# A change to a kernel

A Trainium2 kernel in raw Bass. Each change is traced through the code before it is run; then its result is given, and at the end why.

## The inputs

From the reference program:

~~~python
D_MODEL = 1024
BATCH = 1
SEQ = 256
DEPTH = 1
CHUNK = 64
D_MIX = D_MODEL
D_SSM = D_MIX // 2
SSM_GROUP = 16
N_SSM_GROUPS = D_SSM // SSM_GROUP
SSM_STATE = 64
D_ATT = D_MIX - D_SSM
HEAD_DIM = 64
N_HEADS = D_ATT // HEAD_DIM
Q_BLOCK = 128
N_EXPERTS = 64
TOP_K = 8
N_EXPERT_GROUPS = 8
TOPK_GROUPS = 4
D_EXPERT = 256
D_SHARED = 256
ROUTED_SCALE = 2.5
TOKEN_BLOCK = 128
EPS = 1e-6
DT_MIN = 1e-3
DT_MAX = 1e-1
LAMBDA_RE_MAX = -1e-4
kernel_name = "hymba_s5_stickbreak_moe_block"
_drawn_inputs = setup_inputs
def setup_inputs(seed: int = 0) -> dict:
    key = jax.random.key(seed)
    ks = jax.random.split(key, 32)
    f32 = jnp.float32
    L, G, P, H = DEPTH, N_SSM_GROUPS, SSM_STATE, SSM_GROUP
    nrm = lambda k, shape, s: jax.random.normal(k, shape, f32) * s
    gain = lambda k, shape: 1.0 + 0.01 * jax.random.normal(k, shape, f32)
    d_in = D_SSM + 3 * D_ATT
    return {
        "x": jax.random.normal(ks[0], (BATCH, SEQ, D_MODEL), f32),
        "g_mix": gain(ks[1], (L, D_MODEL)),
        "w_in": nrm(ks[2], (L, D_MODEL, d_in), D_MODEL ** -0.5),
        "lam_re": -0.5 + 0.01 * jax.random.normal(ks[3], (L, G, P), f32),
        "lam_im": jnp.pi * jnp.arange(P, dtype=f32)[None, None, :]
                  + 0.01 * jax.random.normal(ks[4], (L, G, P), f32),
        "b_re": nrm(ks[5], (L, G, P, H), (2.0 * H) ** -0.5),
        "b_im": nrm(ks[6], (L, G, P, H), (2.0 * H) ** -0.5),
        "c_re": nrm(ks[7], (L, G, H, P), (2.0 * P) ** -0.5),
        "c_im": nrm(ks[8], (L, G, H, P), (2.0 * P) ** -0.5),
        "d_skip": jax.random.normal(ks[9], (L, D_SSM), f32),
        "log_step": jax.random.uniform(ks[10], (L, G), f32, math.log(DT_MIN), math.log(DT_MAX)),
        "w_glu": nrm(ks[11], (L, D_SSM, D_SSM), D_SSM ** -0.5),
        "b_glu": nrm(ks[12], (L, D_SSM), 0.01),
        "g_q": gain(ks[13], (L, HEAD_DIM)),
        "g_k": gain(ks[14], (L, HEAD_DIM)),
        "g_out_ssm": gain(ks[15], (L, D_SSM)),
        "g_out_att": gain(ks[16], (L, D_ATT)),
        "w_out": nrm(ks[17], (L, D_MIX, D_MODEL), D_MIX ** -0.5),
        "g_ffn": gain(ks[18], (L, D_MODEL)),
        "w_router": nrm(ks[19], (L, D_MODEL, N_EXPERTS), D_MODEL ** -0.5),
        "router_bias": nrm(ks[20], (L, N_EXPERTS), 0.01),
        "e_w1": nrm(ks[21], (L, N_EXPERTS, D_MODEL, D_EXPERT), D_MODEL ** -0.5),
        "e_w3": nrm(ks[22], (L, N_EXPERTS, D_MODEL, D_EXPERT), D_MODEL ** -0.5),
        "e_w2": nrm(ks[23], (L, N_EXPERTS, D_EXPERT, D_MODEL), D_EXPERT ** -0.5),
        "s_w1": nrm(ks[24], (L, D_MODEL, D_SHARED), D_MODEL ** -0.5),
        "s_w3": nrm(ks[25], (L, D_MODEL, D_SHARED), D_MODEL ** -0.5),
        "s_w2": nrm(ks[26], (L, D_SHARED, D_MODEL), D_SHARED ** -0.5),
    }
def setup_inputs(seed=0):
    import zlib
    import numpy as np
    out = dict(_drawn_inputs(seed))
    spreads = {}
    factors = {}
    for name, (base, spread) in spreads.items():
        noise = np.random.default_rng([zlib.crc32(name.encode()), seed]).standard_normal(out[name].shape)
        drawn = base * np.exp(spread * noise) if base else spread * noise
        out[name] = __import__('jax').numpy.asarray(drawn.astype(out[name].dtype))
    for name, factor in factors.items():
        out[name] = (out[name] * factor).astype(out[name].dtype)
    return out
~~~

## The kernel

This version passes the check below. Parts that the changes do not touch are left out, as marked.

~~~python
from contextlib import ExitStack
import numpy as np
import concourse.bass as bass
from concourse import mybir
FP32 = mybir.dt.float32
BF16 = mybir.dt.bfloat16
I32 = mybir.dt.int32
ALU = mybir.AluOpType
ACT = mybir.ActivationFunctionType
AX = mybir.AxisListType
D = 1024
T = 256
DS = 512
KT = D // 128
# ... lines 15 to 19 left out
E, TOPK, NG, GE, TOPG = 64, 8, 8, 8, 4
F = 256
SLOTS = 32
EB = 4
# ... lines 24 to 30 left out
assert MAX_EXTRA % EB == 0 and MAX_EXTRA >= 2 * (T // 2 * TOPK // (SLOTS + 1)) + N_SMALL
# ... lines 32 to 35 left out
COLS = N_FIXED + RANKED
# ... lines 37 to 60 left out
ROUTED_SCALE = 2.5
# ... lines 62 to 75 left out
def build(nc, I, out):
    ctx = ExitStack()
    with ctx:
# ... lines 79 to 91 left out
        ident = sb("ident", 128)
        small = sb("small", 480)
        ps = [ctx.enter_context(nc.psum_tensor(f"bank{i}", [128, 512], FP32)) for i in range(8)]
# ... lines 95 to 163 left out
        Pm = rx(EB * SLOTS).bitcast(BF16).rearrange("p (a e s) -> p a e s", a=2, e=EB)
        PG = rx(2 * EB * SLOTS).rearrange("p (a e s) -> p a e s", a=2, e=EB)
# ... lines 166 to 189 left out
        def rooms_of(before, loads, table, home, end=None):
            if end is not None:
                again = set(sum(table is AT13 and END13[:end] or table is AT2 and END2[:end] or (), ()))
                return [loads + (times(table, s) + LOADS_BEHIND - N_FIRST + 1) if s in home else times(table, s) + (s in again)
                        for s in (END13 if table is AT13 else END2)[end]], (END13 if table is AT13 else END2)[end]
            it = 0 if before is None else before + 1
# ... lines 196 to 203 left out
        scores, biased, mask, gate_r = (two(rt(2 * E)) for _ in range(4))
        sel_repl = rt(2 * 2 * E)
        sel, repl = two(sel_repl[:, 0:2 * E]), two(sel_repl[:, 2 * E:4 * E])
        P0 = sel_repl.rearrange("p (a e s) -> p a e s", a=2, e=EB)
# ... lines 208 to 213 left out
        mask_b = rt(E).bitcast(BF16).rearrange("p (a e) -> p a e", a=2)
        tri_b = rt(64).bitcast(BF16)
        ones_b = rt(64).bitcast(BF16)
# ... lines 217 to 232 left out
        iota = sm(SLOTS)
        gate = rx(2 * COLS).rearrange("p (a e) -> p a e", a=2)
        pos = rx(2 * COLS).rearrange("p (a e) -> p a e", a=2)
        n_before, n_loads = sm(1).bitcast(I32), sm(1).bitcast(I32)
        gsum = sm(2)
        pgT = rx(5 * 128)[0:E].rearrange("p (w t) -> p w t", w=5)
# ... lines 239 to 248 left out
        tot = sorting[:, 384:384 + E]
# ... lines 250 to 253 left out
        names = """x_in nat_in params_in d_in bc_in wq_lo wq_hi wk_in wv_in wo_in glu_in last13_in last13_third_in sh_in pair_in fifth_in part_in up_part wr_in bias_in
        rsx_ready
        consts_ready masks_ready parts_copied angles_ready s5_ready zeroth ones_ready ssx_ready xC_ready xT_ready lb_ready PW_ready turns_ready
# ... lines 257 to 261 left out
        opa_done oa_added ops_done h_ready h_part ssh_ready rsh_ready hs_ready hT_done hT_act hT_dve rest_ready parts_ready lg_done scores_ready mask_ready pos_done slots_ready pgT_done pgT_evac selx_ready
        extra_done route_ready P_ready PG_ready slots_copied rx_ready cnt_done first_done dve_chain pool_chain sh_up sh_silu sh_act sh_T sh_actT acc_added
# ... lines 264 to 266 left out
        S = {n: sem(n) for n in names}
# ... lines 268 to 283 left out
        def _(sp):
            sp.dma_start(first_in[:, :], I["first"]).then_inc(S["params_in"], 16)
            wi = I["w_in"].rearrange("n p (k c) -> n p k c", k=KT)
            for n in range(KT // 2):
                ks = slice(2 * n, 2 * n + 2)
                if n == 2:
                    sp.dma_start(bc_in, I["bc"]).then_inc(S["bc_in"], 16)
                sp.dma_start(w_in[:, 0, ks], wi[0, :, ks]).then_inc(wu_in[n], 16)
# ... lines 292 to 309 left out
            sp.dma_start(sh_room, I["s_w13"][0]).then_inc(S["sh_in"], 16)
            sp.dma_start(room13[4][:, 2048:4096], w13v[EB + 1, :, 2048:4096]).then_inc(S["pair_in"], 16)
            sp.dma_start(sh2, I["s_w2"].rearrange("o (p j) n -> (o p) j n", j=2)).then_inc(S["sh_in"], 16)
# ... lines 313 to 316 left out
            def load_batch(experts_of, before):
                for p in range(NPAIR):
                    sp.wait_ge(S["up_done"], before * NPAIR + (p + 1))
                    for e in (2 * p, 2 * p + 1):
                        load13(HOME13[e], experts_of[e])
                sp.wait_ge(S["down_done"], before * 2 + 2)
# ... lines 323 to 375 left out
            sp.dma_start(bias_bc, I["router_bias"].to_broadcast([128, E])).then_inc(S["bias_in"], 16)
# ... lines 377 to 408 left out
            sp.dma_start(sh_room, I["s_w13"][1]).then_inc(S["sh_in"], 16)
# ... lines 410 to 536 left out
            with sp.Fori(N_FIRST, x_before + 1) as before:
                load_batch(listed(before * EB + (EB + PLAIN_AT - FIRST_PLAIN * EB)), before)
# ... lines 539 to 547 left out
        def _(pool):
# ... lines 549 to 553 left out
            step(nc.gpsimd.memset(ident[:, :], 0.0))
            nc.gpsimd.affine_select(out=ident[:, :], in_=ident[:, :], compare_op=ALU.not_equal, fill=1.0,
                                    base=0, pattern=[[-1, 128]], channel_multiplier=1).then_inc(S["consts_ready"], 1)
            step(nc.gpsimd.memset(negtri[:, :], -1.0))
            nc.gpsimd.affine_select(out=negtri[:, :], in_=negtri[:, :], compare_op=ALU.is_ge, fill=0.0,
                                    base=0, pattern=[[-1, 128]], channel_multiplier=1).then_inc(S["consts_ready"], 1)
            nc.gpsimd.iota(iota, pattern=[[1, SLOTS]], base=1, channel_multiplier=0,
                           allow_small_or_imprecise_dtypes=True).then_inc(S["consts_ready"], 1)
# ... lines 562 to 572 left out
            for have in (1, 2, 4):
                by = [PW[i][:, have:have + 1, :].to_broadcast([128, have, PR]) for i in range(2)]
# ... lines 575 to 580 left out
            step(nc.gpsimd.tensor_copy(decay, rho.unsqueeze(2).to_broadcast([128, PR, C])))
            nc.gpsimd.memset(decay[:, :, 0:1], 0.0).then_inc(S["turns_ready"], 1)
            pool.wait_ge(S["d_in"], 16)
            step(nc.gpsimd.tensor_tensor(Kdiag, ident[0:H, 0:H].unsqueeze(1).to_broadcast([H, G, H]),
                                         dT[0:H, :].unsqueeze(2).to_broadcast([H, G, H]), ALU.mult))
# ... lines 586 to 599 left out
            step(nc.gpsimd.memset(tri_b, 1.0))
            nc.gpsimd.affine_select(out=tri_b, in_=tri_b, compare_op=ALU.is_gt, fill=0.0, base=0,
                                    pattern=[[1, 128]], channel_multiplier=-1).then_inc(S["masks_ready"], 1)
            nc.gpsimd.memset(ones_b, 1.0).then_inc(S["masks_ready"], 1)
# ... lines 604 to 606 left out
            def count_up(t, pattern, base):
                return nc.gpsimd.iota(t, pattern=pattern, base=base, channel_multiplier=0,
# ... lines 609 to 615 left out
            count_up(wide_offs, [[0, N_WIDE], [-SLOTS, 2]], 0)
            step(nc.gpsimd.memset(unranked[0:E, :], 0.0))
            nc.gpsimd.memset(unranked[0:N_FIXED, :], -1000.0)
            nc.gpsimd.iota(e_col, pattern=[[0, 1]], base=0, channel_multiplier=1,
                           allow_small_or_imprecise_dtypes=True).then_inc(S["rx_ready"], 1)
            pool.wait_ge(S["h_ready"], 2)
            nc.gpsimd.tensor_copy(ident_b, ident[:, :]).then_inc(S["masks_ready"], 1)
        @block.tensor
        def _(pe):
            def mm(out_, lhsT, rhs, start=True, stop=True, **kw):
                return nc.tensor.matmul(out_, lhsT, rhs, start=start, stop=stop, **kw)
# ... lines 627 to 637 left out
            def project_qk(n, a, ks=range(KT)):
                for k in ks:
# ... lines 640 to 646 left out
            def project_v(a, ks=range(KT)):
                for k in ks:
# ... lines 649 to 654 left out
            pe.wait_ge(S["consts_ready"], 1)
# ... lines 656 to 658 left out
            for n in range(8):
                if n >= 4:
                    pe.wait_ge(S["E_act"], n - 3)
                for m in range(4):
                    r, i = (4 * n + m) // 2, m % 2
                    last = nc.tensor.transpose(ps[(0, 1, 6, 7)[n % 4]][:, 128 * m:128 * m + 128],
                                               Et[i][:, 128 * r:128 * r + 128], ident[:, :])
# ... lines 666 to 678 left out
            for i in range(2):
                for r in range(4):
                    last = nc.tensor.transpose(ps[i][:, 128 * r:128 * r + 128], Vs[:, 256 * r + 128 * i:256 * r + 128 * i + 128], ident[:, :])
# ... lines 682 to 699 left out
            for i, n in enumerate((0, 2, 1, 3)):
                for m in range(2):
                    for a in range(2):
                        c0 = 512 * (n // 2) + 128 * (2 * (n % 2) + m)
                        last = nc.tensor.transpose(ps[2 + i][:, 256 * m + 128 * a:256 * m + 128 * a + 128],
                                                   qk[:, a, c0:c0 + 128], ident[:, :])
# ... lines 706 to 739 left out
            def s5_output_pair(n):
# ... lines 741 to 744 left out
                for w, st in enumerate((Sr, Si)):
# ... lines 746 to 762 left out
            pe.wait_ge(S["consts_ready"], 2)
# ... lines 764 to 794 left out
            def turn_y():
                pe.wait_ge(S["y5_gelu"], 2)
                for a in range(2):
                    for q in range(4):
                        j = 2 * q + a
                        last = nc.tensor.transpose(ps[a][:, 128 * q:128 * q + 128], ygel[:, 128 * j:128 * j + 128], ident[:, :])
# ... lines 801 to 815 left out
                    pe.wait_ge(S["sso_evac"], 1)
                for k in range(4):
                    last = mm(ps[n][:, :], mixT[:, k, 128 * a:128 * a + 128],
                              w_out[:, k, 512 * hf:512 * hf + 512], k == 0, k == 3)
                last.then_inc(S["ops_done"], 1)
                if a == 0 and hf == 0:
                    sums_of_squares(sqs, 0, 2)
            def turn_h(a):
                pe.wait_ge(S["h_ready"], a + 1)
                av = acc[:, D * a:D * a + D].rearrange("p (m k) -> p k m", k=KT)
# ... lines 826 to 837 stand in the diff
                if k == KT - 1:
                    last.then_inc(S["sh_up"], 1)
            def turn_even(a):
                pe.wait_ge(S["sh_act"], a + 1)
                nc.tensor.transpose(ps[2 + a][:, 0:128], act_s[a], ident[:, :]).then_inc(S["sh_T"], 1)
            project_state(0, 0)
            project_state(0, 1)
# ... lines 845 to 861 stand in the diff
            mm(ps[6][:, 0:2 * E], tri_b, mask_b)
            mm(ps[4][0:E, 0:1], mask_b[:, 0, :], ones_b[:, 0:1])
            mm(ps[4][0:E, 1:2], mask_b[:, 1, :], ones_b[:, 0:1])
            mm(ps[6][:, 192:192 + E], tri_b, mask_b[:, 1, :], True, False)
# ... lines 866 to 875 stand in the diff
                mm(ps[5][:, 509:510], ones_b[0:E, :], more_b[0:E, :]).then_inc(S["first_done"], 1)
            def list_items():
                pe.wait_ge(S["selx_ready"], 1)
                pe.wait_ge(S["pgT_evac"], 1)
                pe.wait_ge(S["rx_ready"], 1)
                for a in range(2):
                    mm(ps[4][:, RANKED * a:RANKED * a + RANKED], pgT[:, a, :], selx[0:E, :], True, False)
                    mm(ps[4][:, RANKED * a:RANKED * a + RANKED], ones_b[0:E, :], offs[0:E, :], False, True)
                    mm(ps[5][:, RANKED * a:RANKED * a + RANKED], pgT[:, 2 + a, :], selx[0:E, :])
                mm(ps[4][:, 2 * RANKED:2 * RANKED + N_SMALL], pgT[:, 4, :], selx[0:E, SMALL_AT:RANKED])
                mm(ps[5][0:1, 2 * RANKED:3 * RANKED], e_col[0:E, :], selx[0:E, :]).then_inc(S["extra_done"], 1)
            def gather_first(n):
                for k in (2 * n, 2 * n + 1):
                    o = ps[6 + n % 2][:, 256 * (k % 2):256 * (k % 2) + 256].rearrange("p (e a s) -> p a e s", e=EB, a=2)
                    for a in range(2):
                        last = mm(o[:, a], hs[:, a, k, :], P0[:, a])
                last.then_inc(S["gath_done"], 1)
            def gather_slices(n, small=False, sh=None):
                for k in (2 * n, 2 * n + 1):
                    o = ps[6 + n % 2][:, 256 * (k % 2):256 * (k % 2) + 256].rearrange("p (e a s) -> p a e s", e=EB, a=2)
                    if sh is not None:
# ... lines 897 to 903 left out
                                last = mm(ps[6 + n % 2][:, 256 * (k % 2):256 * (k % 2) + 128], parts[w][:, a, k, :], Pm[:, a],
                                          a == 0 and w == 0, a == 1 and w == 2)
                            else:
                                last = mm(o[:, a], parts[w][:, a, k, :], Pm[:, a], w == 0, w == 2)
                last.then_inc(S["gath_done"], 1)
            pe.wait_ge(S["P_ready"], 1)
            pe.wait_ge(S["hs_ready"], 2)
            gather_first(0)
            gather_first(1)
            pe.wait_ge(S["xa"], 1)
# ... lines 914 to 919 stand in the diff
                else:
                    pe.wait_ge(S["sh_actT"], 3)
                for k in ks:
                    last = mm(ps[1][:, 0:F], xTg[:, k, 128:256], sh13[:, k, :], k == 0, k == KT - 1)
                if k == KT - 1:
                    last.then_inc(S["sh_up"], 1)
            def shared_turn(a):
                pe.wait_ge(S["sh_act"], a + 3)
                nc.tensor.transpose(ps[1][:, 0:128], act_o[1][:, 0:128], ident[:, :]).then_inc(S["sh_T"], 1)
            def up(it, p, before, kind, loads=None):
                li, slots = rooms_of(before, loads, AT13, HOME13)
                w13, arrived, count = zip(*(weights13(li[2 * p + i], slots[2 * p + i]) for i in range(2)))
                for i in range(2):
                    pe.wait_ge(arrived[i], count[i])
                if isinstance(before, int) and before == 0 and p == 0:
                    pe.wait_ge(S["pair_in"], 32)
                if isinstance(before, int) and before == 0 and p == 1:
                    pe.wait_ge(S["fifth_in"], 32)
                    pe.wait_ge(S["part_in"], 16)
# ... lines 939 to 944 stand in the diff
                        e = 2 * p + i
                        if kind == "small":
                            rows, bank = slice(32 * e, 32 * e + 32), ps[0]
                        else:
                            rows, bank = slice(64 * i, 64 * i + 64), ps[p]
                        last = mm(bank[rows, :], xTg[:, k, 32 * e:32 * e + 32] if kind == "small" else xTg[:, k, 64 * e:64 * e + 64],
                                  w13[i][:, k, :], k == 0, k == KT - 1)
                    if before is None and p == 0 and k == KT // 2 - 1:
                        last.then_inc(S["up_part"], 1)
                last.then_inc(S["up_done"], 1)
            def up_all(it, before, loads=None, end=None):
                li, slots = rooms_of(before, loads, AT13, HOME13, end)
# ... lines 957 to 972 left out
            def turn(it, p, by=1):
                pe.wait_ge(S["act_ready"], it * NPAIR + (p + 1))
                av = act_o[p].rearrange("p (m j) -> p j m", j=2)
                for j in range(2):
                    last = nc.tensor.transpose(ps[p][:, 128 * j:128 * j + 128], av[:, j, :], ident[:, :])
                last.then_inc(S["t_done"], by)
            def down(it, a, before, kind, loads=None, end=None):
                li, slots = rooms_of(before, loads, AT2, HOME2, end)
# ... lines 981 to 985 left out
                for hf in range(2):
                    for j in range(2):
                        for e in range(EB):
                            if kind == "small":
                                t = actT[0][:, j, 32 * e:32 * e + 32]
                            else:
                                c0 = 64 * (e % 2) + SLOTS * a
                                t = actT[e // 2][:, j, c0:c0 + SLOTS]
# ... lines 994 to 996 left out
            def turn_slots(it, kind):
                pe.wait_ge(S["PG_ready"], it + 1)
                for a in range(2):
                    nc.tensor.transpose(ps[6 + a][:, 0:128], PG[:, a], ident[:, :]).then_inc(S["gt_done"], 1)
# ... lines 1001 to 1012 left out
            def down_and_combine_last(it, before, loads):
# ... lines 1014 to 1036 left out
            def batch(before, kind="plain", was="plain", then="plain", shared=False, loads=None, end=None, sh=None, next_sh=None):
                it = 0 if before is None else before + 1
# ... lines 1039 to 1041 left out
                if kind == "small":
                    combine(before, was, shared)
                    turn_slots(it, kind)
                    up_all(it, before, loads, end)
                else:
                    up(it, 0, before, kind, loads)
                    combine(before, was, shared)
                    turn_slots(it, kind)
                    up(it, 1, before, kind, loads)
                if kind != "small":
                    turn(it, 0)
                if sh is not None:
# ... lines 1054 to 1057 left out
                if then is not None:
                    pe.wait_ge(S["P_ready"], it + 2)
# ... lines 1060 to 1063 left out
                elif sh is None:
                    turn(it, 0, 2)
                if then is not None:
                    pe.wait_ge(S["xa"], it * 2 + 3)
                    gather_slices(2, small, next_sh)
                    pe.wait_ge(S["xd"], it * 2 + 3)
                    gather_slices(3, small, next_sh)
                if sh is not None:
                    shared_turn(sh)
                if then is None:
                    pe.wait_ge(S["acc_added"], before * 4 + 4)
                    down_and_combine_last(it, before, loads)
                    return
                for a in range(1 if kind == "small" else 2):
# ... lines 1078 to 1084 stand in the diff
                list_items()
                turn_slots(0, "plain")
                up(0, 1, None, "plain")
                turn(0, 0)
                pe.wait_ge(S["gm_act"], 1)
                pe.wait_ge(S["gm_dve"], 1)
                pe.wait_ge(S["P_ready"], 2)
                pe.wait_ge(S["parts_ready"], 1)
                gather_slices(0)
                gather_slices(1)
                turn(0, 1)
                pe.wait_ge(S["route_ready"], 1)
                pe.wait_ge(S["sh_actT"], 2)
                down(0, 0, None, "plain")
                pe.wait_ge(S["xa"], 3)
                gather_slices(2)
# ... lines 1101 to 1107 stand in the diff
                      FIRST_BATCHES[it + 1] if it + 1 < N_FIRST else "plain", sh=beside(it), next_sh=beside(it + 1))
            x_before = pe.value_load(n_before[0:1, :], min_val=N_NORMAL - 2, max_val=N_NORMAL - 2 + MAX_FULL)
            x_loads = pe.value_load(n_loads[0:1, :], min_val=N_NORMAL - 2 - LOADS_BEHIND,
                                    max_val=N_NORMAL - 2 - LOADS_BEHIND + MAX_FULL)
            with pe.Fori(N_FIRST - 1, x_before) as before:
                batch(before, loads=before - LOADS_BEHIND)
            batch(x_before, then="small", loads=x_loads)
            batch(x_before + 1, "small", then="small", shared=True, loads=x_loads + 1, end=0)
            batch(x_before + 2, "small", "small", None, loads=x_loads + 1, end=1)
        @block.scalar
        def _(act):
            def copy(out_, in_, scale=1.0):
                return nc.scalar.activation(out_, in_, ACT.Copy, scale=scale)
# ... lines 1121 to 1124 left out
            def scale_x(n):
                act.wait_ge(xT_in[n], 16)
                for k in (2 * n, 2 * n + 1):
                    copy(hnC[:, k, :], xT[:, k, :], scale=g_mix[:, k:k + 1]).then_inc(S["xC_ready"], 1)
# ... lines 1129 to 1139 left out
            for k in range(KT):
                copy(chunked(hnT[:, k, :]), hnC[:, k, :].rearrange("p (a q c) -> p a q c", a=2, q=4)).then_inc(S["xT_ready"], 1)
            act.wait_ge(S["s5_ready"], 1)
            act.wait_ge(S["ones_ready"], 1)
            copy(EtV[0][:, :, L - 1, :], Bbar[0])
            copy(EtV[1][:, :, L - 1, :], Bbar[1]).then_inc(S["zeroth"], 1)
            copy(GmV[0][:, :, 0, :], Ct[0])
            copy(GmV[1][:, :, 0, :], Ct[1], scale=-1.0).then_inc(S["zeroth"], 1)
            copy(Tm, ones_col.to_broadcast([128, G * 128]), scale=0.0).then_inc(S["zeroth"], 1)
            for i, (arrived, rows, square) in enumerate((("x_in", acc, reg_b), ("nat_in", x_nat, x_nat))):
# ... lines 1150 to 1167 left out
            for j in range(4):
                last = copy(rsx4[:, j:j + 1], tok_t[:, j:j + 1], scale=tok_y[:, j:j + 1])
            last.then_inc(S["rsx_ready"], 1)
            act.wait_ge(S["rsx_ready"], 1)
            def evac_u(a):
                act.wait_ge(S["u_done"], a + 1)
                copy(uvv[:, a], ps[a][:, :].rearrange("p (g h) -> p g h", g=G), scale=rsx[:, a:a + 1]).then_inc(S["u_evac"], 1)
            evac_u(0)
            evac_u(1)
            def evac_qk(n):
                for a in range(2):
# ... lines 1179 to 1181 left out
                    copy(qk[:, a, 512 * n:512 * n + 512], bank[:, :], scale=rs_nat[:, a:a + 1]).then_inc(S["qk_evac"], 1)
            def evac_v(a):
                act.wait_ge(S["v_done"], a + 1)
                copy(v[:, a, :], ps[6 + a][:, :], scale=rs_nat[:, a:a + 1]).then_inc(S["v_evac"], 1)
            evac_qk(0)
            for n in range(8):
                act.wait_ge(S["E_done"], n + 1)
                copy(Em[:, 512 * n:512 * n + 512], ps[(0, 1, 6, 7)[n % 4]][:, :]).then_inc(S["E_act"], 1)
            act.wait_ge(S["U_ready"], 1)
            for b in range(2):
                act.wait_ge(S["V_done"], b + 1)
                copy(Vs[:, 512 * b:512 * b + 512], ps[b][:, :]).then_inc(S["V_act"], 1)
            evac_qk(1)
            for half in range(2):
                act.wait_ge(S["K_done"], half + 1)
                for m in range(4):
                    copy(Kv[:, 2 * m + half:G:8, :],
                         ps[2 + 2 * half][32 * m:32 * m + H, :].rearrange("p (n x) -> p n x", n=4)).then_inc(S["K_evac"], 1)
            act.wait_ge(S["gq_ready"], 1)
            for i, n in enumerate((0, 2, 1, 3)):
# ... lines 1202 to 1204 left out
                copy(t[:, m:m + 2, :], ps[2 + i][:, :].rearrange("p (m t) -> p m t", m=2), scale=g).then_inc(S["qkT_act"], 1)
# ... lines 1206 to 1216 left out
            def evac_pv(m):
# ... lines 1218 to 1220 left out
                copy(mixT[:, 4 + m, :].rearrange("p (a q c) -> p a q c", a=2, q=4), src, scale=g_oa[:, m:m + 1]).then_inc(S["pv_act"], 1)
# ... lines 1222 to 1241 left out
            copy(mixV[:, 0], ps[0][:, :].rearrange("p (q m c) -> p q m c", q=4, m=4)).then_inc(S["yT_act"], 1)
# ... lines 1243 to 1246 left out
            def scale_h(a):
                act.wait_ge(S["rsh_ready"], a + 1)
                copy(hs[:, a], acc[:, D * a:D * a + D].rearrange("p (m k) -> p k m", k=KT), scale=rsh[:, a:a + 1]).then_inc(S["hs_ready"], 1)
            for a in range(2):
# ... lines 1251 to 1254 left out
                for k in range(4, KT):
                    last = copy(hT[:, k, 128 * a:128 * a + 128], ps[3 + 2 * a][:, 128 * (k - 4):128 * (k - 4) + 128],
                                scale=g_ffn[:, k:k + 1])
                last.then_inc(S["hT_act"], 1)
# ... lines 1259 to 1261 left out
            act.wait_ge(S["lg_done"], 2)
            for a in range(2):
                last = nc.scalar.activation(scores[:, a], ps[7][:, E * a:E * a + E], ACT.Sigmoid, scale=rsh[:, a:a + 1])
            last.then_inc(S["scores_ready"], 1)
            scale_h(1)
            act.wait_ge(S["hs_ready"], 2)
            copy(parts[0], hs).then_inc(S["parts_copied"], 1)
            def shared_silu(a):
                act.wait_ge(S["sh_up"], a + 3)
                nc.scalar.activation(silu_o[1][:, 0:128], ps[1][:, 0:128], ACT.Silu).then_inc(S["sh_silu"], 1)
# ... lines 1272 to 1280 stand in the diff
                for k in (4 * n, 4 * n + 1):
                    last = copy(xTg[:, k, 0:w], ps[6][:, 256 * (k % 2):256 * (k % 2) + w], scale=g_ffn[:, k:k + 1])
                last.then_inc(S["xa"], 1)
            def silu(it, p, by=1):
                act.wait_ge(S["up_done"], it * NPAIR + (p + by))
                nc.scalar.activation(silu_o[p], ps[p][:, 0:256], ACT.Silu).then_inc(S["silu_done"], by)
            def turned(it, p, by=1):
                act.wait_ge(S["t_done"], it * NPAIR + (p + 1))
                copy(actT[p], ps[p][:, 0:256].rearrange("p (j s) -> p j s", j=2)).then_inc(S["actT_ready"], by)
            def y_out(it, a, by=1):
                act.wait_ge(S["down_done"], it * 2 + (a + 1))
                copy(y_s[:, a, 0:512], ps[y_bank(a)][:, :]).then_inc(S["y_act"], by)
            for n in range(4):
                act.wait_ge(S["gath_done"], n + 1)
# ... lines 1295 to 1300 stand in the diff
                act.wait_ge(S["gt_done"], it * 2 + 1)
                copy(PT[:, 0, :], ps[6][:, 0:128]).then_inc(S["gm_act"], 1)
            def batch(it, kind="plain", then="plain", sh=None, next_sh=None):
                by = 2 if kind == "small" else 1
                if kind == "small":
                    slots_out(it)
                    silu(it, 0, by)
                else:
                    silu(it, 0)
                    slots_out(it)
                    silu(it, 1)
                if kind != "small" or sh is not None or then is None:
                    turned(it, 0, by)
                if sh is not None:
                    shared_silu(sh)
                if then is not None:
# ... lines 1317 to 1319 left out
                elif sh is None and then is not None:
                    turned(it, 0, by)
                if then is not None:
                    gathered(it + 1, 1, then == "small", next_sh)
                if sh is not None:
                    act.wait_ge(S["sh_T"], sh + 3)
                    copy(actT_s[sh][:, 1, :], ps[1][:, 0:128]).then_inc(S["sh_actT"], 1)
                if then is None:
                    for n, (c0, c1) in enumerate(LAST_COLUMNS):
                        act.wait_ge(S["down_done"], it * 2 + (n + 1))
                        copy(y_s[:, 0, c0:c1], ps[n % 2][:, 0:c1 - c0]).then_inc(S["y_act"], 1)
# ... lines 1331 to 1335 left out
            for a in range(2):
                act.wait_ge(S["sh_T"], a + 1)
                copy(actT_s[a][:, 0, :], ps[2 + a][:, 0:128]).then_inc(S["sh_actT"], 1)
# ... lines 1339 to 1359 left out
        def _(dve):
# ... lines 1361 to 1365 left out
            def tt(out_, a, b, op):
                return nc.vector.tensor_tensor(out_, a, b, op)
            def ts(out_, a, s1, op0, s2=None, op1=ALU.bypass):
                return nc.vector.tensor_scalar(out_, a, s1, s2, op0, op1)
            def stt(out_, a, s1, b, op0, op1):
                return nc.vector.scalar_tensor_tensor(out=out_, in0=a, scalar=s1, in1=b, op0=op0, op1=op1)
            def rsqrt_of_mean(ss, w, count):
                m, y, t = nm[:, 0:w], ny[:, 0:w], nt[:, 0:w]
                step(ts(m, ss, 1.0 / count, ALU.mult, EPS, ALU.add))
                ts(nh[:, 0:w], m, -0.5, ALU.mult)
                step(ts(y.bitcast(I32), m.bitcast(I32), -0.5, ALU.mult, RSQRT_MAGIC, ALU.add))
                for _ in range(3):
                    step(tt(t, y, y, ALU.mult))
                    step(tt(t, t, nh[:, 0:w], ALU.mult))
                    step(stt(y, t, 1.5, y, ALU.add, ALU.mult))
# ... lines 1381 to 1395 left out
            step(ts(lr, lam_re, -1e-4, ALU.min))
            dve.wait_ge(S["exps_ready"], 1)
            step(tt(mag, lr, ls, ALU.mult))
            ts(rho, mag, float(L), ALU.mult).then_inc(S["angles_ready"], 1)
            step(tt(th, li, ls, ALU.mult))
            step(ts(th2[:, PR:2 * PR], th, float(L), ALU.mult))
            step(ts(turns, th2, 1.0 / TWO_PI, ALU.mult, ROUND_MAGIC, ALU.add))
            step(ts(turns, turns, ROUND_MAGIC, ALU.subtract))
            for part in two_pi_parts():
                step(stt(th2, turns, -part, th2, ALU.mult, ALU.add))
            ts(th2, th2, PI_DOWN, ALU.min, -PI_DOWN, ALU.max).then_inc(S["angles_ready"], 1)
            dve.wait_ge(S["exps_ready"], 2)
            step(tt(cos2, cos2, cos2, ALU.mult))
            step(ts(cos2, cos2, -2.0, ALU.mult, 1.0, ALU.add))
# ... lines 1410 to 1412 left out
            ts(t1, lbr, -1.0, ALU.add)
# ... lines 1414 to 1425 left out
            def over_h(w):
                return w.unsqueeze(2).to_broadcast([128, PR, H])
# ... lines 1428 to 1432 left out
            def products(outs, mats, powers, j0, negative, late=None):
                count = L - 1 if outs is EtV else L
                def over(w):
                    return w.unsqueeze(1).to_broadcast([128, count, PR, H])
                m = [over(w) for w in mats]
                w = [x.unsqueeze(3).to_broadcast([128, count, PR, H]) for x in powers]
# ... lines 1439 to 1444 left out
                if outs is GmV:
# ... lines 1446 to 1448 left out
                if late is not None:
                    late()
                step(tt(tmp, m[1], w[0], ALU.mult))
                if negative:
                    return stt(of[1], of[1], -1.0, flat, ALU.mult, ALU.subtract)
# ... lines 1454 to 1464 left out
            for have in (1, 2, 4, 8, 16):
                by = [rot[i][:, have:have + 1, :].to_broadcast([128, have, PR]) for i in range(2)]
# ... lines 1467 to 1469 left out
            ts(gq, gq, float(DH) ** -0.5, ALU.mult).then_inc(S["gq_ready"], 1)
            def norm_heads(n):
# ... lines 1472 to 1478 left out
                for a in range(2):
                    q3 = qk[:, a, 512 * n:512 * n + 512].rearrange("p (h d) -> p h d", d=DH)
                    tt(q3, q3, y[:, 8 * a:8 * a + 8].unsqueeze(2).to_broadcast([128, 8, DH]), ALU.mult).then_inc(S["qk_normed"], 1)
# ... lines 1482 to 1518 left out
            def clamp(h):
# ... lines 1520 to 1522 left out
                ts(attE[h % 2], ps[2 + h % 4][:, 0:384], 80.0, ALU.min).then_inc(S["zc_ready"], 1)
# ... lines 1524 to 1551 left out
            def add_projection(a, hf, bank, col):
                part = acc[:, D * a + 512 * hf:D * a + 512 * hf + 512]
                return stt(part, bank[:, :], rso[:, col + a:col + a + 1], part, ALU.mult, ALU.add)
# ... lines 1555 to 1570 left out
            for m in range(4):
                ts(mixT[:, m, :], mixT[:, m, :], g_os[:, m:m + 1], ALU.mult).then_inc(S["ys_ready"], 1)
# ... lines 1573 to 1583 left out
            def turn_copy(a, k):
                return ts(hT[:, k, 128 * a:128 * a + 128], ps[2 + 2 * a][:, 128 * k:128 * k + 128], g_ffn[:, k:k + 1], ALU.mult)
            def turned_h(a):
# ... lines 1587 to 1589 left out
                last.then_inc(S["hT_dve"], 1)
            def start_root(a):
                dve.wait_ge(S["ssh_ready"], a + 1)
                m = nm[:, 0:1]
                step(ts(m, ssx[:, a:a + 1], 1.0 / D, ALU.mult, EPS, ALU.add))
                ts(root_h, m, -0.5, ALU.mult)
                step(ts(root.bitcast(I32), m.bitcast(I32), -0.5, ALU.mult, RSQRT_MAGIC, ALU.add))
            def half_step():
                step(stt(root_t, root, root, root_h, ALU.mult, ALU.mult))
            def full_step(a=None):
                if a is None:
                    step(stt(root, root_t, 1.5, root, ALU.add, ALU.mult))
                else:
                    stt(rsh[:, a:a + 1], root_t, 1.5, root, ALU.add, ALU.mult).then_inc(S["rsh_ready"], 1)
# ... lines 1604 to 1627 left out
            step(tt(biased, scores, bias_bc.unsqueeze(1).to_broadcast([128, 2, E]), ALU.add))
# ... lines 1629 to 1633 left out
            gi = gs.unsqueeze(3).to_broadcast([128, 2, NG, NG])
            gj = gs.unsqueeze(2).to_broadcast([128, 2, NG, NG])
            tt(gt_c, gj, gi, ALU.is_gt)
            step(tt(eq_c, gj, gi, ALU.is_equal))
            dve.wait_ge(S["masks_ready"], 3)
            step(tt(eq_c, eq_c, lower.unsqueeze(1).to_broadcast([128, 2, NG, NG]), ALU.mult))
            step(tt(gt_c, gt_c, eq_c, ALU.add))
            step(nc.vector.tensor_reduce(rk1, gt_c, AX.X, ALU.add))
            step(ts(lim, rk1, TOPG - 0.5, ALU.subtract, -LIMIT, ALU.mult))
            b4 = biased.rearrange("p a (g x) -> p a g x", g=NG)
            s4 = sel.rearrange("p a (g x) -> p a g x", g=NG)
            step(tt(s4, b4, lim.unsqueeze(3).to_broadcast([128, 2, NG, GE]), ALU.min))
            for a in range(2):
                step(nc.vector.max(top8[:, a, :], sel[:, a, :]))
                step(nc.vector.match_replace(out=repl[:, a, :], in_to_replace=top8[:, a, :], in_values=sel[:, a, :], imm_value=BIG))
            tt(mask_b, repl, sel, ALU.not_equal).then_inc(S["mask_ready"], 1)
# ... lines 1650 to 1661 stand in the diff
                dve.wait_ge(S["slots_copied"], g)
                for a in range(2):
                    last = tt(Pm[:, a], iota.unsqueeze(1).to_broadcast([128, EB, SLOTS]),
                              pos_b[:, a].unsqueeze(2).to_broadcast([128, EB, SLOTS]), ALU.is_equal)
                last.then_inc(S["P_ready"], 1)
            def place_gates(g):
                dve.wait_ge(S["P_ready"], g + 1)
# ... lines 1669 to 1680 stand in the diff
                step(nc.vector.tensor_copy(cnt2[c, :], ps[4][c, 0:2]))
                tt(most[c, :], cnt2[c, 0:1], cnt2[c, 1:2], ALU.max)
                step(tt(cnt[c, :], cnt2[c, 0:1], cnt2[c, 1:2], ALU.add))
                row = ps[4][c, E:2 * E]
                ts(beats, row, cnt[c, :], ALU.is_gt)
                ts(over32[c, :], cnt[c, :], float(SLOTS), ALU.is_gt)
                step(stt(ties, row, cnt[c, :], tri_b[c, 0:E], ALU.is_equal, ALU.mult))
                step(tt(beats, beats, ties, ALU.add))
                step(nc.vector.tensor_reduce(rank[c, :], beats[:, N_FIXED:E], AX.X, ALU.add))
                step(tt(rank[c, :], rank[c, :], unranked[c, :], ALU.add))
                ts(wide[c, :], rank[c, :], N_WIDE - 0.5, ALU.is_lt)
                step(ts(lone[c, :], rank[c, :], N_WIDE + N_PLAIN - 0.5, ALU.is_gt))
                step(stt(wide[c, :], rank[c, :], -0.5, wide[c, :], ALU.is_gt, ALU.mult))
                step(tt(lone[c, :], lone[c, :], over32[c, :], ALU.mult))
                ts(depth0[c, :], wide[c, :], 1.0, ALU.add)
                step(stt(more[c, :], most[c, :], float(SLOTS), wide[c, :], ALU.is_gt, ALU.mult))
                step(tt(depth0[c, :], depth0[c, :], lone[c, :], ALU.subtract))
                step(tt(more[c, :], lone[c, :], more[c, :], ALU.subtract))
                for full in range(SLOTS, T // 2, SLOTS):
                    step(stt(more[c, :], most[c, :], float(full), more[c, :], ALU.is_gt, ALU.add))
                nc.vector.tensor_copy(more_b[c, :], more[c, :]).then_inc(S["cnt_done"], 1)
                ts(selx[c, :], iota_rank[c, :], rank[c, :], ALU.is_equal)
                step(ts(lone[c, :], lone[c, :], -1.0, ALU.mult, 1.0, ALU.add))
            def choose_items():
                dve.wait_ge(S["first_done"], 1)
                nc.vector.tensor_copy(first[c, :], ps[5][c, 508:509])
                step(ts(n_full, ps[5][:, 509:510], 1.0 / EB, ALU.mult, 0.5 - 0.5 / EB, ALU.add))
                step(ts(n_full, n_full, ROUND_MAGIC, ALU.add))
                step(ts(n_full, n_full, ROUND_MAGIC, ALU.subtract))
                ts(n_before, n_full, float(N_NORMAL - 2), ALU.add)
                ts(n_loads, n_full, float(N_NORMAL - 2 - LOADS_BEHIND), ALU.add)
                ts(selx[c, SMALL_AT:RANKED], selx[c, SMALL_AT:RANKED], lone[c, :], ALU.mult)
                step(ts(depth[c, :], iota_x[c, :], first[c, :], ALU.subtract))
                extra = selx[c, EXTRA_AT:SMALL_AT]
                step(ts(extra, depth[c, :], more[c, :], ALU.is_lt))
                step(stt(extra, depth[c, :], 0.0, extra, ALU.is_ge, ALU.mult))
                nc.vector.memset(offs[c, :], 0.0)
                step(ts(depth[c, :], depth[c, :], depth0[c, :], ALU.add, -float(SLOTS), ALU.mult))
                tt(offs[c, 0:PLAIN_AT], wide_offs[c, :], selx[c, 0:PLAIN_AT], ALU.mult)
                tt(offs[c, EXTRA_AT:SMALL_AT], depth[c, :], extra, ALU.mult).then_inc(S["selx_ready"], 1)
            def take_list():
                dve.wait_ge(S["extra_done"], 1)
                n = RANKED
                step(nc.vector.tensor_copy(pos[:, :, N_FIXED:COLS], ps[4][:, 0:2 * n].rearrange("p (a k) -> p a k", a=2)))
                nc.vector.tensor_copy(pos[:, 1, N_FIXED + SMALL_AT:COLS], ps[4][:, 2 * n:2 * n + N_SMALL])
                nc.vector.tensor_copy(gate[:, :, N_FIXED:COLS], ps[5][:, 0:2 * n].rearrange("p (a k) -> p a k", a=2))
                nc.vector.tensor_copy(experts[0:1, :], ps[5][0:1, 2 * n:3 * n]).then_inc(S["route_ready"], 1)
            def gathered(g, n, small=False, sh=None):
                dve.wait_ge(S["gath_done"], g * 4 + (2 * n + 2))
                w = 128 if small and sh is None else 256
                for k in (4 * n + 2, 4 * n + 3):
                    last = ts(xTg[:, k, 0:w], ps[7][:, 256 * (k % 2):256 * (k % 2) + w], g_ffn[:, k:k + 1], ALU.mult)
                last.then_inc(S["xd"], 1)
            def shared_activate(a):
# ... lines 1735 to 1740 stand in the diff
            for a in range(2):
                dve.wait_ge(S["sh_silu"], a + 1)
                stt(act_s[a], ps[2 + a][:, 128:256], rsh[:, a:a + 1], silu_s[a], ALU.mult, ALU.mult).then_inc(S["sh_act"], 1)
            rank_experts()
            dve.wait_ge(S["parts_copied"], 1)
            dve.wait_ge(S["gath_done"], 4)
            tt(rest, hs, parts[0], ALU.subtract).then_inc(S["rest_ready"], 1)
            choose_items()
            dve.wait_ge(S["parts_copied"], 2)
            dve.wait_ge(S["rest_ready"], 1)
# ... lines 1751 to 1760 left out
            def add_batch(it, added, order=(0, 1, 2, 3)):
                if added is not None:
                    dve.wait_ge(S["acc_added"], added)
                for n, c in enumerate(order):
# ... lines 1765 to 1767 left out
            def batch(before, kind="plain", then="plain", at=None, sh=None, next_sh=None):
                it = 0 if before is None else before + 1
# ... lines 1770 to 1772 left out
                if isinstance(before, int) and before == 0:
                    add_batch(before, None)
                else:
                    add_batch(before, before * 4)
                slots_out(it)
                if then is not None:
# ... lines 1779 to 1784 left out
                if sh is not None:
                    shared_activate(sh)
                if then is not None:
                    gathered(it + 1, 0, then == "small", next_sh)
                    gathered(it + 1, 1, then == "small", next_sh)
                if then is None:
# ... lines 1791 to 1812 left out
            with dve.Fori(N_FIRST - 1, x_before) as before:
                batch(before, at=before * EB + (2 * EB + N_FIXED + PLAIN_AT - FIRST_PLAIN * EB))
# ... lines 1815 to 1820 left out
            for n, (c0, c1) in enumerate(LAST_COLUMNS):
# ... lines 1822 to 1864 left out
~~~

## The check

Each version is built for the chip and then run in the instruction-level simulator with its race detector on. The run must end, and the outputs must be finite and agree with the reference within bounds. A version can fail by a data race, a semaphore race, a deadlock, NaN or inf, wrong values, a read of memory that it has not written, or a refusal by the build. The simulator fills memory that was never written with NaN and refuses most reads of bytes that still belong to an earlier tile.

## Change 1, to the kernel above

~~~diff
--- before.py
+++ after.py
@@ -826,12 +826,13 @@
                 for k in range(KT):
                     last = nc.tensor.transpose(ps[2 + 2 * a + k // 4][:, 128 * (k % 4):128 * (k % 4) + 128], av[:, k, :], ident[:, :])
                 last.then_inc(S["hT_done"], 1)
-            def router_logits(a):
+            def router_logits(a, ks):
                 pe.wait_ge(S["hT_act"], a + 1)
                 pe.wait_ge(S["hT_dve"], a + 1)
-                for k in range(KT):
+                for k in ks:
                     last = mm(ps[7][:, E * a:E * a + E], hT[:, k, 128 * a:128 * a + 128], w_rt[:, k, :], k == 0, k == KT - 1)
-                last.then_inc(S["lg_done"], 1)
+                if k == KT - 1:
+                    last.then_inc(S["lg_done"], 1)
             def shared_even(a, ks):
                 for k in ks:
                     last = mm(ps[2 + a][:, 0:F], hT[:, k, 128 * a:128 * a + 128], sh13[:, k, :], k == 0, k == KT - 1)
@@ -845,17 +846,16 @@
             project_state(1, 0)
             turn_h(0)
             project_state(1, 1)
-            pe.wait_ge(S["sh_in"], 32)
-            pe.wait_ge(S["hT_act"], 1)
-            pe.wait_ge(S["hT_dve"], 1)
-            shared_even(0, range(0, 2))
-            turn_h(1)
             pe.wait_ge(S["wr_in"], 16)
             pe.wait_ge(S["h_part"], 1)
-            router_logits(0)
-            router_logits(1)
-            shared_even(0, range(2, KT))
-            shared_even(1, range(KT))
+            router_logits(0, range(0, 4))
+            turn_h(1)
+            router_logits(0, range(4, KT))
+            pe.wait_ge(S["sh_in"], 32)
+            shared_even(0, range(0, 1))
+            router_logits(1, range(KT))
+            shared_even(0, range(1, KT))
+            shared_even(1, range(0, 6))
             pe.wait_ge(S["mask_ready"], 1)
             pe.wait_ge(S["masks_ready"], 1)
             pe.wait_ge(S["masks_ready"], 2)
@@ -866,10 +866,12 @@
             mm(ps[6][:, 192:192 + E], ones_b, mask_b[:, 0, :], False, True)
             mm(ps[4][0:E, E:2 * E], ones_b[:, 0:E], mask_b[:, 0, :], True, False)
             mm(ps[4][0:E, E:2 * E], ones_b[:, 0:E], mask_b[:, 1, :], False, True).then_inc(S["pos_done"], 1)
+            shared_even(1, range(6, KT))
+            def turn_table(w, t):
+                return nc.tensor.transpose(ps[1][0:E, 128 * w:128 * w + 128], t, ident[:, :])
             pe.wait_ge(S["slots_ready"], 1)
-            for w, t in enumerate((pos[:, 0, 0:E], pos[:, 1, 0:E], gate[:, 0, 0:E], gate[:, 1, 0:E])):
-                last = nc.tensor.transpose(ps[1][0:E, 128 * w:128 * w + 128], t, ident[:, :])
-            nc.tensor.transpose(ps[0][0:E, 0:128], tot, ident[:, :]).then_inc(S["pgT_done"], 1)
+            turn_table(0, pos[:, 0, 0:E])
+            turn_table(1, pos[:, 1, 0:E])
             def count_extras():
                 pe.wait_ge(S["cnt_done"], 1)
                 mm(ps[5][0:E, 508:509], tri_b[0:E, 0:E], more_b[0:E, :])
@@ -914,6 +916,10 @@
             gather_first(2)
             pe.wait_ge(S["xd"], 1)
             gather_first(3)
+            pe.wait_ge(S["slots_ready"], 2)
+            turn_table(2, gate[:, 0, 0:E])
+            turn_table(3, gate[:, 1, 0:E])
+            nc.tensor.transpose(ps[4][0:E, 128:256], tot, ident[:, :]).then_inc(S["pgT_done"], 1)
             def shared_up(a, ks):
                 if a == 0:
                     pe.wait_ge(S["sh_in"], 48)
@@ -939,6 +945,8 @@
                 if isinstance(before, int) and before == SHARED_BESIDE[1] and p == 1:
                     pe.wait_ge(S["sh_actT"], 4)
                 for k in range(KT):
+                    if before is None and p == 0 and k == KT // 2:
+                        count_extras()
                     if before is None and p == 0 and k % 2 == 0:
                         pe.wait_ge(S["xd" if k % 4 else "xa"], k // 4 + 1)
                     for i in range(2):
@@ -1078,7 +1086,6 @@
                     pe.wait_ge(S["acc_added"], before * 4 + (2 * a + 2))
                     down(it, a, before, kind, loads, end)
             def first_batch():
-                pe.wait_ge(S["pgT_evac"], 1)
                 up(0, 0, None, "plain")
                 turn_even(0)
                 turn_even(1)
@@ -1101,7 +1108,6 @@
                 pe.wait_ge(S["xd"], 3)
                 gather_slices(3)
                 down(0, 1, None, "plain")
-            count_extras()
             first_batch()
             for it in range(1, N_FIRST):
                 batch(it - 1, FIRST_BATCHES[it], FIRST_BATCHES[it - 1],
@@ -1272,9 +1278,6 @@
             act.wait_ge(S["sh_up"], 2)
             for a in range(2):
                 nc.scalar.activation(silu_s[a], ps[2 + a][:, 0:128], ACT.Silu, scale=rsh[:, a:a + 1]).then_inc(S["sh_silu"], 1)
-            act.wait_ge(S["pgT_done"], 1)
-            copy(pgT[:, 0:4, :], ps[1][0:E, :].rearrange("p (w t) -> p w t", w=4))
-            copy(pgT[:, 4, :], ps[0][0:E, 0:128]).then_inc(S["pgT_evac"], 1)
             def gathered(g, n, small=False, sh=None):
                 act.wait_ge(S["gath_done"], g * 4 + (2 * n + 1))
                 w = 128 if small and sh is None else 256
@@ -1295,6 +1298,9 @@
                 for k in (2 * n, 2 * n + 1):
                     last = copy(xTg[:, k, :], ps[6 + n % 2][:, 256 * (k % 2):256 * (k % 2) + 256], scale=g_ffn[:, k:k + 1])
                 last.then_inc(S["xd" if n % 2 else "xa"], 1)
+            act.wait_ge(S["pgT_done"], 1)
+            copy(pgT[:, 0:4, :], ps[1][0:E, :].rearrange("p (w t) -> p w t", w=4))
+            copy(pgT[:, 4, :], ps[4][0:E, 128:256]).then_inc(S["pgT_evac"], 1)
             act.wait_ge(S["rest_ready"], 1)
             copy(parts[1], rest).then_inc(S["parts_copied"], 1)
             def slots_out(it):
@@ -1650,12 +1656,19 @@
             step(tt(mask, repl, sel, ALU.not_equal))
             step(tt(gate_r, scores, mask, ALU.mult))
             step(nc.vector.tensor_reduce(gsum, gate_r, AX.X, ALU.add))
+            dve.wait_ge(S["pos_done"], 1)
+            stt(pos[:, :, 0:E], ps[6][:, 0:2 * E].rearrange("p (a e) -> p a e", a=2), 1.0, mask, ALU.add, ALU.mult).then_inc(S["slots_ready"], 1)
+            dve.wait_ge(S["consts_ready"], 3)
+            dve.wait_ge(S["slots_ready"], 1)
+            for a in range(2):
+                last = tt(P0[:, a], iota.unsqueeze(1).to_broadcast([128, EB, SLOTS]),
+                          pos[:, a, 0:EB].unsqueeze(2).to_broadcast([128, EB, SLOTS]), ALU.is_equal)
+            last.then_inc(S["P_ready"], 1)
+            stt(tot, ps[6][:, 192:192 + E], 1.0, mask[:, 1], ALU.add, ALU.mult)
             step(nc.vector.reciprocal(gsum, gsum))
             for a in range(2):
-                ts(gate[:, a, 0:E], gate_r[:, a, :], gsum[:, a:a + 1], ALU.mult, ROUTED_SCALE, ALU.mult)
-            dve.wait_ge(S["pos_done"], 1)
-            stt(pos[:, :, 0:E], ps[6][:, 0:2 * E].rearrange("p (a e) -> p a e", a=2), 1.0, mask, ALU.add, ALU.mult)
-            stt(tot, ps[6][:, 192:192 + E], 1.0, mask[:, 1], ALU.add, ALU.mult).then_inc(S["slots_ready"], 1)
+                last = ts(gate[:, a, 0:E], gate_r[:, a, :], gsum[:, a:a + 1], ALU.mult, ROUTED_SCALE, ALU.mult)
+            last.then_inc(S["slots_ready"], 1)
             def place(g, at):
                 nc.vector.tensor_copy(gate_b, gate[:, :, bass.ds(at, EB)])
                 nc.vector.tensor_copy(pos_b, pos[:, :, bass.ds(at, EB)]).then_inc(S["slots_copied"], 1)
@@ -1669,12 +1682,6 @@
                 for a in range(2):
                     last = tt(PG[:, a], Pm[:, a], gate_b[:, a].unsqueeze(2).to_broadcast([128, EB, SLOTS]), ALU.mult)
                 last.then_inc(S["PG_ready"], 1)
-            dve.wait_ge(S["consts_ready"], 3)
-            dve.wait_ge(S["slots_ready"], 1)
-            for a in range(2):
-                last = tt(P0[:, a], iota.unsqueeze(1).to_broadcast([128, EB, SLOTS]),
-                          pos[:, a, 0:EB].unsqueeze(2).to_broadcast([128, EB, SLOTS]), ALU.is_equal)
-            last.then_inc(S["P_ready"], 1)
             c = slice(0, E)
             def rank_experts():
                 dve.wait_ge(S["rx_ready"], 1)
@@ -1735,6 +1742,7 @@
                 dve.wait_ge(S["sh_silu"], a + 3)
                 tt(act_o[1][:, 0:128], silu_o[1][:, 0:128], ps[1][:, 128:256], ALU.mult).then_inc(S["sh_act"], 1)
             dve.wait_ge(S["P_ready"], 1)
+            dve.wait_ge(S["slots_ready"], 2)
             for a in range(2):
                 last = tt(PG[:, a], P0[:, a], gate[:, a, 0:EB].unsqueeze(2).to_broadcast([128, EB, SLOTS]), ALU.mult)
             last.then_inc(S["PG_ready"], 1)
~~~

### Trace

1. Hunks in order.
 - `router_logits(a, ks)`: takes a k range; `lg_done` is posted only at k == 7. Bank `ps[7]`.
 - PE order: `router_logits(0, 0..3)`, `turn_h(1)`, `router_logits(0, 4..7)`, wait `sh_in` 32, `shared_even(0, 0)`, `router_logits(1)`, `shared_even(0, 1..7)`, `shared_even(1, 0..5)`. Banks 2, 3, 4, 5, 7.
 - After `pos_done`: `shared_even(1, 6..7)`, then only the two `pos` tables turned into `ps[1]` after `slots_ready` 1.
 - After `gather_first(3)`: wait `slots_ready` 2, the two `gate` tables into `ps[1]`, `tot` into `ps[4][0:E, 128:256]` (formerly `ps[0]`), `pgT_done`.
 - `up`: `count_extras()` moved inside the first batch's k loop at k == 4, bank 5.
 - `first_batch`: the `pgT_evac` wait at its head is gone; the earlier `count_extras()` call is gone.
 - ACT: the `pgT` evacuation moved behind the four first-gather copies, now reading `ps[4][0:E, 128:256]`.
 - DVE: `pos`, then `P0` (`P_ready`), then `tot`, then `reciprocal` and gates; `slots_ready` now reaches 2. The old `P0` block is removed.
 - DVE: `PG` also waits for `slots_ready` 2.

2. Router and shared products. `turn_h(0)` writes banks 2 and 3; `router_logits(0, ...)` waits `hT_act` 1 and `hT_dve` 1 before anything else. Does the split of the sum for a = 0 hurt? Between k = 3 and k = 4 only `turn_h(1)` runs, into banks 4 and 5, so no start in bank 7 clears written bits there. The a = 1 group starts in bank 7 after k = 7 of a = 0. `lg_done` reaches 1 and 2, and ACT waits for 2. This closes.

3. `shared_even(0, range(0, 1))` opens a group in `ps[2]`, already evacuated since `hT_dve` and `hT_act` were waited for. Bank 3 takes a = 1, split at k = 6 around the count products, which write banks 6 and 4. Bank 4 held `turn_h(1)`; `router_logits(1)` waited for both of its evacuations. `sh_up` is posted at k == KT - 1 for each a, so it reaches 2. This closes.

4. DVE's early `P0`. `P0` is a view of `sel_repl`, which also holds `sel` and `repl`. Could it overwrite them before they are read? `tt(mask_b, repl, sel, ...)` posts `mask_ready`, which PE needs before `pos_done`; `step(tt(mask, repl, sel, ...))` and two further steps stand in front. `dve.wait_ge(S["pos_done"], 1)` follows. `pos` is read after `dve.wait_ge(S["slots_ready"], 1)`, which its own writer posts. `iota` is covered by `consts_ready` 3. This closes.

5. DVE's late `tot`. The new order is:
 `last.then_inc(S["P_ready"], 1)`
 `stt(tot, ps[6][:, 192:192 + E], 1.0, mask[:, 1], ALU.add, ALU.mult)`
 So columns 192 to 255 of bank 6 are read after `P_ready` has been posted. Who may write bank 6 then? PE runs:
 `pe.wait_ge(S["P_ready"], 1)`, `pe.wait_ge(S["hs_ready"], 2)`, `gather_first(0)`.
 For n = 0, k = 0: `ps[6 + n % 2][:, 256 * (k % 2):256 * (k % 2) + 256]` is `ps[6][:, 0:256]`. The view `"p (e a s) -> p a e s"` with e = 4, a = 2, s = 32 covers all 256 columns over both a, columns 192 to 255 being e = 3.

6. Is some other wait between them? On the PE queue after `pos_done`: `slots_ready` 1, which the `pos` instruction posts, before `P0` and `tot`; then `P_ready` 1; then `hs_ready` 2, posted by ACT in `scale_h`. ACT's `scale_h(1)` follows `scores_ready` and waits for `rsh_ready`, neither of which comes from the `tot` instruction. The first wait that covers `tot` is `pe.wait_ge(S["slots_ready"], 2)`, after `gather_first(3)`. Thus nothing makes `gather_first(0)` wait for the `tot` read.

7. Was it ordered earlier? In the old order `stt(tot, ...).then_inc(S["slots_ready"], 1)` came before the DVE wait on `slots_ready` 1 and before `P0`, so `P_ready` implied the read was over. The reorder loses that. The Trainium skill (PSUM) says that TensorE writing and VectorE reading one bank and quadrant at once raises an error without arbitration, and that engines are independent. DVE starts `tot` directly behind the instruction that releases PE, so the two accesses also lie close in time. The finding is an unordered read and write of the very same bytes.

8. The new home of `tot` in bank 4. PE writes `ps[4][0:E, 128:256]` after `slots_ready` 2, `xd` 1 and `gather_first(3)`. DVE's `rank_experts` reads `ps[4][c, 0:2]` and `ps[4][c, E:2 * E]`, columns 0 to 1 and 64 to 127, after the `sh_silu` waits. Its first completion signal for PE is `cnt_done`, and PE waits for that only in `count_extras`, inside `up` and later. So these bank 4 accesses are unordered too: disjoint columns, same bank and quadrants. This is a second conflict of the same kind, dependent on whether disjoint columns count; by the PSUM page they do on the chip.

9. Evacuation and cycles. ACT waits `gath_done` 1 to 4, then `pgT_done`. PE needs `xa` 1 and `xd` 1 for gathers 2 and 3, posted by the first two ACT copies, so PE reaches `pgT_done`. `up(0, 0)` waits `xa` and `xd` up to 2, posted before ACT's `pgT` wait. `count_extras` at k == 4 waits `cnt_done`, which DVE posts after `sh_silu` 2, `rx_ready` and the gates; none of these depends on the second half of `up(0, 0)`. No cycle appears in the printed lines.

10. Removed `pgT_evac` wait. `up(0, 0)` writes `ps[0]`, no longer the room of `tot`. `up(0, 1)` overwrites `ps[1]` only behind `list_items`, which waits for `pgT_evac` 1. `list_items` also rewrites bank 4 after that wait. `PG` now waits for `slots_ready` 2 before reading `gate`. `tot` is finished before `slots_ready` 2, since the `step` on `reciprocal` and the gates stand behind it on DVE. These close.

11. Weighing. Step 5 is unordered on every schedule and touches identical PSUM bytes; step 8 is a lesser conflict met later. Wrong values in `tot` could follow, but the detector should report the unordered pair first. The forecast is a data race in bank 6 between DVE's `tot` read and `gather_first(0)`.

Verdict before the run: it fails with a data race (chance of passing: 4 in 100).

### Result

The version failed with a data race.

~~~text
PsumBankConflict: PSUM bank conflict (core 0): PE WRITE(bank6) and the earlier DVE READ(bank6) both use PSUM bank 6, partitions 0-31, and nothing orders them: the earlier instruction is DVE instruction #267 and engine PE is only synchronized with DVE instructions through #266.
Prior Instruction I-5751 : DVE TensorScalarPtr out=[dt.float32@wreg_set+8576:[[16384, 128], [1, 64]]] in=[dt.float32@bank6_set+192:[[512, 128], [1, 64]], 1, dt.float32@wreg_set+9024:[[16384, 128], [1, 64]]] op0=AluOpType.add reverse0=False op1=AluOpType.mult reverse1=False apply_transpose=False is_tensor_scalar_addr=False is_scalar_tensor_tensor=True is_tensor_tensor_scan=False negate_second_output=False 
Current Instruction I-2050 :  PE Matmult wait:S[hs_ready]>=2 out=[dt.float32@bank6_set:[[512, 128], [64, 4], [1, 32]]] in=[dt.float32@wreg_set+9216:[[16384, 128], [1, 128]], dt.float32@reg_ab_set+2048:[[4096, 128], [1, 128]]] start_tensor_calc=True stop_tensor_calc=True tile_size=(128, 128) tile_position=(0, 0) 
~~~

## Trying a fix

Step 5 found this: DVE #267 is the `tot` read of bank 6 from column 192, and PE I-2050 is `gather_first(0)`, released by #266, the last `P0` write. Step 8's bank 4 conflict is mended too: `tot` turns only behind `cnt_done`.

~~~diff
--- before.py
+++ after.py
@@ -875,4 +875,5 @@
             def count_extras():
                 pe.wait_ge(S["cnt_done"], 1)
+                nc.tensor.transpose(ps[4][0:E, 128:256], tot, ident[:, :]).then_inc(S["pgT_done"], 1)
                 mm(ps[5][0:E, 508:509], tri_b[0:E, 0:E], more_b[0:E, :])
                 mm(ps[5][:, 509:510], ones_b[0:E, :], more_b[0:E, :]).then_inc(S["first_done"], 1)
@@ -920,5 +921,4 @@
             turn_table(2, gate[:, 0, 0:E])
             turn_table(3, gate[:, 1, 0:E])
-            nc.tensor.transpose(ps[4][0:E, 128:256], tot, ident[:, :]).then_inc(S["pgT_done"], 1)
             def shared_up(a, ks):
                 if a == 0:
@@ -1658,4 +1658,5 @@
             step(nc.vector.tensor_reduce(gsum, gate_r, AX.X, ALU.add))
             dve.wait_ge(S["pos_done"], 1)
+            stt(tot, ps[6][:, 192:192 + E], 1.0, mask[:, 1], ALU.add, ALU.mult)
             stt(pos[:, :, 0:E], ps[6][:, 0:2 * E].rearrange("p (a e) -> p a e", a=2), 1.0, mask, ALU.add, ALU.mult).then_inc(S["slots_ready"], 1)
             dve.wait_ge(S["consts_ready"], 3)
@@ -1665,5 +1666,4 @@
                           pos[:, a, 0:EB].unsqueeze(2).to_broadcast([128, EB, SLOTS]), ALU.is_equal)
             last.then_inc(S["P_ready"], 1)
-            stt(tot, ps[6][:, 192:192 + E], 1.0, mask[:, 1], ALU.add, ALU.mult)
             step(nc.vector.reciprocal(gsum, gsum))
             for a in range(2):
~~~

`slots_ready` 1 and `P_ready` 1 now both follow the `tot` read, and `cnt_done` follows every bank 4 read of `rank_experts`. `pgT_done` still rises once; ACT has posted `xa` 2 and `xd` 2 before waiting for it, so no cycle appears. The remaining risk is the change's later `gate` reads and `pgT` writes, whose room left-out loads or writes may reuse. Chance of passing: 77 in 100.

The patched version passed the check.

The pass confirms both orders in the simulator; the patched version was not run on a chip. It cures the fault by order: the `tot` read precedes both releases, and bank 4 is rewritten only behind `cnt_done`. Neither move was tested alone. It adds order beyond the change: `pos` now queues behind `tot`, and the `pgT` copies wait until k == 4 of `up(0, 0)`. Between `pos` and `P0` would also do for the `tot` read.

## Why change 1 failed

The rule is that an increment does not cover the instructions behind it on its engine, so a PSUM read placed behind the increment stays open to whatever the released engine writes before a wait that covers the read. In the passing kernel the `tot` read itself carried `then_inc(S["slots_ready"], 1)`, and PE waited for that before its table transposes and every gather. There the transposed `tot` also went to `ps[0]`, away from the counts that `rank_experts` reads in bank 4.

A chip can be harmed: by the Trainium skill's PSUM page, overlapping accesses to one bank and quadrant are not arbitrated, raise an error and corrupt reads; `gather_first` also overwrites these columns.

The trace in hindsight. The trace's forecast was right. Steps 5 and 6 decided it: the release of PE comes before the `tot` read, and the first PE wait that covers the read follows `gather_first(3)`. Step 8 left open whether disjoint columns count; the message words its conflict by bank and partitions, so likely they do for the checker. Its bank 4 pair is likely a real second fault, but no run shows it. The pass also bears out step 9 on cycles, for the simulator, and with the `tot` transpose now inside `count_extras`. It bears out step 10's dropped `pgT_evac` wait too: the patched `up(0, 0)` runs without one, and `list_items` still has it.

To carry over. When a semaphore increment is moved to an earlier instruction, or a PSUM access is moved behind it, list which banks the released engine reads or writes next and check that some wait still orders each access left behind the increment with the reads and writes of its bank and quadrants.
